# A change to a kernel

A Trainium2 kernel in raw Bass. Each change is traced through the code before it is run; then its result is given, and at the end why.

## The inputs

From the reference program:

~~~python
D_MODEL = 1024
BATCH = 1
SEQ = 256
DEPTH = 2
N_MIXERS = 2
N_SELF_HEADS = 12
N_MEM_HEADS = 4
HEAD_DIM = 64
SELF_WIDTH = N_SELF_HEADS * HEAD_DIM
MEM_WIDTH = N_MEM_HEADS * HEAD_DIM
MIX_WIDTH = SELF_WIDTH + MEM_WIDTH
N_MEM = 256
D_FF = -(-8 * D_MODEL // (3 * 256)) * 256
FOX_Q_BLOCK = 128
MOBA_BLOCK = 256
MOBA_TOPK = 3
MOBA_Q_CHUNK = 32
N_FOX_LAYERS = (DEPTH + 1) // 2
N_MOBA_LAYERS = DEPTH // 2
FOX_PROJ = 3 * SELF_WIDTH + N_SELF_HEADS + MEM_WIDTH
MOBA_PROJ = 3 * SELF_WIDTH + MEM_WIDTH
NEG = -1e30
RMS_EPS = 1e-6
DEPTH_2 = 1
CHUNK = 64
Q_BLOCK = 128
EPS = 1e-6
MLA_HEADS = 8
QK_NOPE = 64
QK_ROPE = 32
QK_HEAD = QK_NOPE + QK_ROPE
V_HEAD = 64
Q_LORA = 256
KV_LORA = 128
ROPE_THETA = 10000.0
LRU_WIDTH = 1024
LRU_BLOCKS = 8
LRU_BW = LRU_WIDTH // LRU_BLOCKS
CONV_WIDTH = 4
LRU_C = 8.0
PEER_HEADS = 8
N_KEYS = 128
N_EXPERTS = N_KEYS * N_KEYS
PEER_DKEY = 256
PEER_HALF = PEER_DKEY // 2
PEER_TOPK = 16
TOKEN_BLOCK = 128
_drawn_inputs = setup_inputs
def setup_inputs(seed=0):
    out = dict(first_inputs(seed))
    for name, value in second_inputs(seed + 1).items():
        if name != "x":
            out[name + "_2"] = value
    return out
def setup_inputs(seed=0):
    import zlib
    import numpy as np
    out = dict(_drawn_inputs(seed))
    spreads = {}
    factors = {'norm_mix': 3.374,
     'norm_mem': 8.0,
     'b_ada_2': 2.693,
     'norm1_g_2': 8.0,
     'q_a_norm_g_2': 8.0,
     'kv_a_norm_g_2': 8.0,
     'q_norm_g_2': 8.0,
     'k_norm_g_2': 8.0,
     'conv_b_2': 5.206,
     'b_rg_2': 30.474,
     'b_ig_2': 21.498,
     'norm2_g_2': 44.634}
    for name, (base, spread) in spreads.items():
        noise = np.random.default_rng([zlib.crc32(name.encode()), seed]).standard_normal(out[name].shape)
        drawn = base * np.exp(spread * noise) if base else spread * noise
        out[name] = __import__('jax').numpy.asarray(drawn.astype(out[name].dtype))
    for name, factor in factors.items():
        out[name] = (out[name] * factor).astype(out[name].dtype)
    return out
~~~

## The kernel

This version passes the check below. Parts that the changes do not touch are left out, as marked.

~~~python
from contextlib import ExitStack
import numpy as np
import concourse.bass as bass
from concourse import mybir
P = 128
T = 256
NB = T // P
D = 1024
KC = D // P
FF = 2816
NF = FF // P
HEADS = 12
ITEMS = 32
DH = 64
QKH = 96
NOPE, ROPE = 64, 32
MH = 8
LAG = 3
RING = 6
ADA_SLOTS = 3
ADA_FF0 = ADA_SLOTS * (NF - 4) // 2
SPLITS = 3
DMAU = 2
EXPK = 16
GROUPS = 16
# ... lines 26 to 32 stand in the diff
LRU_C = 8.0
F32 = mybir.dt.float32
F32R = mybir.dt.float32r
U32 = mybir.dt.uint32
I32 = mybir.dt.int32
ALU = mybir.AluOpType
ACT = mybir.ActivationFunctionType
AXX = mybir.AxisListType.X
LAYER_TILES = [21, 20]
PAIRS = 4
FUSED = (("qm", 0, 0), ("qm", 1, 1), ("q", 0, 1), ("k", 0, 1), ("v", 0, 1), ("v", 1, 0),
         ("q", 1, 1), ("k", 1, 1), ("q", 2, 1), ("k", 2, 1), ("v", 2, 0), ("v", 3, 0),
         ("q", 3, 1), ("k", 3, 1), ("q", 4, 1), ("k", 4, 1), ("v", 4, 0), ("v", 5, 0),
         ("q", 5, 1), ("k", 5, 1), ("wo", 0, 1), ("wo", 1, 1)) + tuple(("wo", c, 0) for c in range(2, KC))
FREE_STEPS = (5, 10, 11, 17)
PAIR_ORDER = (6, 7, 0, 1, 2, 3, 4, 5)
HELD = 3
EARLY = 6
FQ_BANK = 1
NORM_BANK = 3
ROPE_BANK = 6
WARM = 6
STARTING = 13
PROJ_UNITS = [33, 32]
LAYER_AT = [0, PROJ_UNITS[0] + 3 * NF]
FUSED_AT = [LAYER_AT[0] + 5, LAYER_AT[1] + 4]
def stream_order():
    order = []
    for layer in range(2):
        at, gate = LAYER_AT[layer], 1 - layer
        first = {"q": at + 4 + gate, "k": at + 10 + gate, "v": at + 16 + gate, "qm": at + 22 + gate, "wo": at + 24 + gate}
        order += list(range(at, at + 4 + gate))
        order += [first[kind] + c for kind, c, _ in FUSED]
        order += list(range(at + PROJ_UNITS[layer], at + PROJ_UNITS[layer] + 3 * NF))
    order += list(range(LAT_AT, WA_AT))
    order += [WA_AT + 3 * pair for pair in range(4)]
    order += [WA_AT + 3 * pair + 1 + o for pair in range(4) for o in range(2)]
    order += list(range(WO2_AT, N_UNITS))
    return order
def tile_banks(layer):
    names = [("km", 0), ("km", 1), ("vm", 1)] + [("gate", 0)] * (1 - layer)
    names += [(kind, c) for kind, c, _ in FUSED if kind != "v" or c % 2]
    return {name: a % 4 for a, name in enumerate(names)}
# ... lines 76 to 124 left out
CONST = {}
_at = 0
for _name, _n in (("ident", P), ("ones", T), ("causal", T), ("chunked", T), ("dist", T),
                  ("pick", HEADS * P), ("iota", 16), ("freq", 16)):
    CONST[_name] = _at
    _at += _n
N_CONST = _at
def two_blocks(nc, wstream, x_t, mem_t, cols, const, head_gains, c_rows, positions, w_krope, w_uq, w_ukv,
               w_rg, w_ig, sub_keys, w_ada, expert_u, expert_v, out):
    with ExitStack() as ctx:
# ... lines 135 to 141 left out
        ring = sb("ring", [P, RING * D])
# ... lines 143 to 158 left out
        attn = sb("attn", [P, 4 * KC * T])
        QT = attn[:, 0:2048].rearrange("p (c t) -> p c t", c=KC)
        KT = attn[:, 4096:6144].rearrange("p (c t) -> p c t", c=KC)
        V = attn[:, 6144:8192].rearrange("p (b e) -> p b e", b=NB)
        HT = attn[:, 2048:4096].rearrange("p (c t) -> p c t", c=KC)
# ... lines 164 to 167 left out
        late = sb("late", [P, 8192])
        LG = late[:, 4096:6144].rearrange("p (c t) -> p c t", c=KC)
        MN = late[:, 6144:8192].rearrange("p (c t) -> p c t", c=KC)
# ... lines 171 to 178 left out
        ada_parts = [ada[:, 0:D], ada[:, D:2 * D], late[:, 5120:6144]]
# ... lines 180 to 194 left out
        con = sb("con", [P, N_CONST])
        col = sb("col", [P, N_COLS])
        gains = sb("gains", [P, 2, QKH])
        cs = late[:, 4096:5120]
        pos_i = sb("pos_i", [P, NB], I32)
        wkr = sb("wkr", [P, KC, ROPE])
        wuq = latw[:, 0:2 * MH * QKH].rearrange("p (k e) -> p k e", k=2)
        wukv = latw[:, 2 * MH * QKH:]
        HL, = beneath("heads_lo", [P, 1, KC, T])
        wrg = sb("wrg", [P, KC, P])
        wig = sb("wig", [P, KC, P])
        key_split, = beneath("key_split", [P, 1, 2 * D])
        subk = sb("subk", [P, 16, NKEYS])
        RS = sb("RS", [P, T])
        RM = sb("RM", [P, T])
        mod = sb("mod", [P, 48])
        adat = sb("adat", [P, ADA_SLOTS])
        spare = sb("spare", [P, 1])
        blank = sb("blank", [P, P])
        gs1 = sb("gs1", [P, 8])
        gs2 = sb("gs2", [P, 8])
        nmax = sb("nmax", [P, 8])
        ssum = sb("ssum", [P, 8])
        rsum = sb("rsum", [P, 8])
        FY, FG, FT, FQ = (mid[:, a * T:(a + 1) * T] for a in range(16, 20))
        MG = [latw[:, c * T:(c + 1) * T] for c in range(10)]
        MG += [w[:, 2 * c:2 * c + 2, :].rearrange("p c t -> p (c t)") for w in (wrg, wig) for c in range(4)][:6]
        Y = attn[:, 4096:6144].rearrange("p (c t) -> p c t", c=KC)
        DG = soft[:, 0:2 * T]
        two_sums = sb("two_sums", [P, KC, 2])
        roots = sb("roots", [P, 6, NB])
        gsf = sb("gsf", [P, 8])
        lat_shift = sb("lat_shift", [P, 6])
        query_shift = sb("query_shift", [P, 6])
        KR = sb("KR", [P, NB, 2, ROPE])
        ang = sb("ang", [P, 8, 32])
        hs8 = sb("hs8", [P, 4, 16])
        spl = sb("spl", [P, 5, 8])
        QQ = [(ada if j < 8 else latw)[:, (j % 8) * T:(j % 8 + 1) * T] for j in range(16)]
        S = mid[:, 0:4096]
        side = [attn[:, 2048 + a * D:2048 + (a + 1) * D] for a in range(2)]
        side += [late[:, 4096 + a * D:4096 + (a + 1) * D] for a in range(4)]
        side += [mid[:, 2048 + a * D:2048 + (a + 1) * D] for a in range(2)]
        side += [MEM[:, 4 * a:4 * a + 4, :].rearrange("p c t -> p (c t)") for a in range(2)]
# ... lines 239 to 248 stand in the diff
        EQ = soft[:, KC * 2 * (P + 1):KC * 2 * (P + 1) + 2 * T]
        PROD = tk[:, 1536:2048]
        pk_i = sb("pk_i", [P, 112], U32)
        idx = sb("idx", [P, 3, EXPK], U32)
        dot = sb("dot", [P, 2, EXPK])
        gel = sb("gel", [P, 8])
        wts = sb("wts", [P, 8])
        gexp = sb("gexp", [P, 2, 20])
        prob = sb("prob", [P, 2, EXPK])
        best2 = sb("best2", [P, 2, EXPK])
        ident = con[:, CONST["ident"]:CONST["ident"] + P]
        ones = con[:, CONST["ones"]:CONST["ones"] + T]
        causal = con[:, CONST["causal"]:CONST["causal"] + T]
        chunked = con[:, CONST["chunked"]:CONST["chunked"] + T]
        dist = con[:, CONST["dist"]:CONST["dist"] + T]
        iota16 = con[:, CONST["iota"]:CONST["iota"] + 16]
        freq = con[:, CONST["freq"]:CONST["freq"] + 16]
        def colv(name, c=0):
            return col[:, COLS[name] + c:COLS[name] + c + 1]
        PS = ctx.enter_context(nc.psum_tensor("PS", [P, 8, 512], F32))
        H2N = [PS[:, 4 + 2 * b:6 + 2 * b, :].rearrange("p a e -> p (a e)") for b in range(NB)]
        unit_landed = [sem(f"unit_landed{s}") for s in range(RING)]
        units_begun = sem("units_begun")
        hi_ready = sem("hi_ready")
        split_begun = sem("split_begun")
        mh_ready, ml_ready = sem("mh_ready"), sem("ml_ready")
        xh_ready, xl_ready = sem("xh_ready"), sem("xl_ready")
        fh_ready, fl_ready = sem("fh_ready"), sem("fl_ready")
        latent_loaded = sem("latent_loaded")
        blank_set, units_set = sem("blank_set"), sem("units_set")
        mem_landed = sem("mem_landed")
        cols_loaded, x_loaded, setup_loaded = sem("cols_loaded"), sem("x_loaded"), sem("setup_loaded")
        const_loaded = sem("const_loaded")
        ada_landed = [sem(f"ada_landed{s}") for s in range(ADA_SLOTS)]
        ada_used = sem("ada_used")
        x_updated = sem("x_updated")
        tile_for = {"act": sem("tile_for_act"), "vec": sem("tile_for_vec"), "res": sem("tile_for_residual"),
                    "std": sem("sum_for_std")}
        took = {"act": sem("act_took"), "vec": sem("vec_took"), "res": x_updated, "std": sem("std_ready")}
        residual_squared, summed = sem("residual_squared"), sem("summed")
        squared, normed, mem_normed = sem("squared"), sem("normed"), sem("mem_normed")
        vec_step, act_step = sem("vec_step"), sem("act_step")
# ... lines 291 to 322 left out
        row_landed = [sem(f"row_landed{k}") for k in range(SLOTS)]
        h2_ready = sem("h2_ready")
        diag_ready, row_used = sem("diag_ready"), sem("row_used")
# ... lines 326 to 346 left out
        def raw(u):
            return ring[:, (u % RING) * D:(u % RING + 1) * D]
# ... lines 349 to 377 left out
        def _(sp):
# ... lines 379 to 384 left out
            def load(u, a, i=None):
                sp.dma_start(ring[:, (u % RING) * D:(u % RING + 1) * D], unit_rows(a, i)).then_inc(unit_landed[u % RING], 16)
            for layer in range(2):
                at = LAYER_AT[layer]
                for u in range(at, at + PROJ_UNITS[layer]):
# ... lines 390 to 393 left out
                    if u == RING:
                        sp.dma_start(con[:], const).then_inc(const_loaded, 16)
                    if u >= RING:
                        sp.wait_ge(units_begun, u - RING + 1)
                    load(u, order[u])
                at += PROJ_UNITS[layer]
                with sp.Fori(0, 3 * NF // RING) as i:
                    for m in range(RING):
                        sp.wait_ge(units_begun, i * RING + (at + m - RING + 1))
                        load(at + m, at + m, i)
            def load_side(pair):
                for j in range(2 * pair, 2 * pair + 2):
                    sp.dma_start(side[j], unit_rows(order[SPLIT_UNITS + j])).then_inc(query_landed[pair], 16)
            for u in range(LAT_AT, SPLIT_UNITS + 16 - SIDE):
                if u == WL_AT + RING:
                    sp.wait_ge(rec_ready, KC)
                    load_side(3)
                    load_side(4)
                    load_side(1)
                if u == WO2_AT + RING:
                    sp.wait_ge(split_begun, WL_AT + 1)
                    load_side(0)
                if u == SPLIT_UNITS + RING - 1:
                    sp.wait_ge(split_begun, WO2_AT + 1)
                    load_side(2)
                sp.wait_ge(units_begun, u - RING + 1)
                load(u, order[u + SIDE] if u >= SPLIT_UNITS else order[u])
            sp.wait_ge(result_ready, 1)
            sp.dma_start(out[0], XNAT[:, 0, :]).then_inc(stored, 16)
            for g in range(2):
                sp.wait_ge(result_ready, g + 2)
                sp.dma_start(out[1][:, g * 512:(g + 1) * 512], XNAT[:, 1, g * 512:(g + 1) * 512]).then_inc(stored, 16)
            sp.wait_ge(stored, 16 * 3)
        @block.gpsimd
        def _(gp):
            gp.wait_ge(unit_landed[RING - 1], 16)
            for dst, src in ((cs, c_rows), (gains[:], head_gains), (pos_i[:], positions), (wkr[:], w_krope)):
                gp.dma_start(dst, src).then_inc(setup_loaded, 16)
            for s in range(ADA_SLOTS):
                gp.dma_start(ada_parts[s], w_ada[s]).then_inc(ada_landed[s], 16)
            with gp.Fori(1, 48 // ADA_SLOTS) as i:
                for s in range(ADA_SLOTS):
                    gp.wait_ge(ada_used, i * ADA_SLOTS + (s + 1 - ADA_SLOTS))
                    gp.dma_start(ada_parts[s],
                                 w_ada[bass.ds(i * ADA_SLOTS + s, 1)].rearrange("o p e -> (o p) e")).then_inc(ada_landed[s], 16)
            gp.wait_ge(down_done, 2 * NF)
            for dst, src in ((wuq, w_uq), (wukv, w_ukv), (wrg[:], w_rg), (wig[:], w_ig)):
# ... lines 441 to 447 stand in the diff
                    gp.wait_ge(tables_joined, 16 * JOINS)
                    gp.wait_ge(idx_ready, 1)
                elif i == EXPK // 2 or k == 0:
                    gp.wait_ge(idx_ready, n + 2)
                if i in freed_by_query:
                    gp.wait_ge(query_made, freed_by_query[i])
                if i >= SLOTS:
                    gp.wait_ge(row_used, i - SLOTS + 1)
                gp.indirect_dma_start(UV[i % SLOTS], None, expert_uv,
                                      bass.IndirectOffsetOnAxis(ap=idx[:, n % 3, k:k + 1], axis=0)
                                      ).then_inc(row_landed[i % SLOTS], 16)
            for i in range(ROWS):
                row(i)
        @block.tensor
        def _(pe):
            due, one, own = counts()
            free = {}
            made = {"act": 0, "vec": 0, "res": 0, "std": 0}
            unit = [0]
            def begin(bank):
                if bank in free:
                    pe.wait_ge(*free[bank])
            def handed(bank, by):
                made[by] += 1
                free[bank] = (took[by], made[by])
                return 1
            def slot_of(u):
                pe.wait_ge(unit_landed[u % RING], 16 * (u // RING + 1))
                return lambda k: ring[:, (u % RING) * D + k * P:(u % RING) * D + (k + 1) * P]
            def next_unit():
                unit[0] += 1
                return slot_of(unit[0] - 1)
            def tile_T(bank, by, src, waits=None):
                begin(bank)
                w = next_unit()
                for k in range(KC):
                    if waits is not None:
                        pe.wait_ge(waits, due(waits))
                    mm = pe.matmul(PS[:, bank, 0:T], w(k), src[:, k, :], start=(k == 0), stop=(k == KC - 1))
                    if k == 0:
                        mm.then_inc(units_begun, 1)
                mm.then_inc(tile_for[by], handed(bank, by))
            def split_T(out, u, i, xh, xl, hi_waits=None, lo_waits=None):
# ... lines 491 to 509 left out
            def pair_half(bank, u, half, x):
# ... lines 511 to 515 left out
                for b in range(NB):
                    for q in range(4):
                        k = 4 * half + q
                        whi, wlo = (w[:, q * T:(q + 1) * T] for w in (hi_of(u), lo_of(u)))
                        for x, w in ((xh, whi), (xh, wlo), (xl, whi)):
                            first = b == 0 and q == 0 and w is whi and x is xh
                            mm = pe.matmul(PS[:, bank, b * T:(b + 1) * T], x[:, k, b * P:(b + 1) * P], w,
                                           start=first and half == 0, stop=(k == KC - 1 and x is xl), skip_group_check=True)
                            if first:
# ... lines 525 to 539 left out
            def keep_busy(times, bank=6):
                for _ in range(times):
                    pe.matmul(PS[:, bank, 0:T], ident, ones, start=True, stop=True)
            def transpose_tile(bank, by, parts):
                begin(bank)
                for q, (src, m, n) in enumerate(parts):
                    mm = pe.transpose(PS[0:n, bank, q * P:q * P + m], src, ident[0:m, 0:m])
                mm.then_inc(tile_for[by], handed(bank, by))
            def group_scores(layer, g):
# ... lines 549 to 567 left out
                for hh, r in enumerate(rows):
                    if fox:
                        c0 = CONST["pick"] + (2 * pair + hh) * P
                        mm = pe.matmul(PS[:, 4 + hh, 0:nk], con[r, c0:c0 + P], FT[r, 0:nk], start=False, stop=True)
                        mm.then_inc(scores_ready, 1)
            def group_turn(layer, g):
# ... lines 574 to 579 left out
                for hh in range(2):
                    for kc in range(nk // P):
                        mm = pe.transpose(out[:, hh, kc * P:(kc + 1) * P], probs[:, hh, kc * P:(kc + 1) * P], ident)
# ... lines 583 to 603 left out
            def out_part(bank, u, chunks, first=False, last=False, signal=False):
                pe.wait_ge(hi_ready, u + 1)
                for w, heads in ((hi_of(u), HH), (lo_of(u), HH), (hi_of(u), HL)):
                    if first is False:
                        pe.wait_ge(units_begun, u + 1)
                    for k in chunks:
                        mm = pe.matmul(PS[:, bank, 0:T], w[:, k * P:(k + 1) * P], heads[:, k, :],
                                       start=first, stop=last and heads is HL and k == chunks[-1], skip_group_check=True)
                        if signal:
                            mm.then_inc(split_begun, 1)
                        first = signal = False
                return mm
            pair_taken = {}
            def first_block(layer):
# ... lines 618 to 637 left out
                for s, (kind, c, _) in enumerate(FUSED[:-KC]):
# ... lines 639 to 652 left out
                    if layer == 0 and (kind, c) == ("v", 0):
                        pe.wait_ge(fcum_ready, due(fcum_ready))
                        begin(FQ_BANK)
                        for b in range(NB):
                            mm = pe.transpose(PS[:, FQ_BANK, b * P:(b + 1) * P], FT[:, b * P:(b + 1) * P], ident)
# ... lines 658 to 661 left out
                for c in range(HELD):
# ... lines 663 to 666 left out
                    out_part(bank["wo", c], u, PAIR_ORDER[:EARLY], first=True, signal=c == 0)
# ... lines 668 to 675 left out
                out_part(bank["wo", HELD], out_at + HELD, PAIR_ORDER[:EARLY], first=True)
                pe.wait_ge(heads_lo, base + 16)
                for c in range(HELD + 1):
                    mm = out_part(bank["wo", c], out_at + c, PAIR_ORDER[7 if c < HELD else EARLY:], last=True, signal=c > 0)
                    mm.then_inc(tile_for["res"], handed(bank["wo", c], "res"))
                for c in range(HELD + 1, KC):
                    u = out_at + c
                    begin(bank["wo", c])
                    mm = out_part(bank["wo", c], u, PAIR_ORDER, first=True, last=True, signal=True)
                    mm.then_inc(tile_for["res"], handed(bank["wo", c], "res"))
            def feed_forward(layer):
# ... lines 687 to 702 left out
                def down(f, par, u, i, first=False, last=False):
# ... lines 704 to 707 left out
                    for o in range(KC):
                        out_o = PS[:, 4 + o // 2, (o % 2) * T:(o % 2 + 1) * T]
                        whi, wlo = (w[:, o * P:(o + 1) * P] for w in (hi_of(u), lo_of(u)))
                        mm = pe.matmul(out_o, whi, FH[:, par, :], start=first and o % 2 == 0, stop=False,
# ... lines 712 to 715 left out
                        mm = pe.matmul(out_o, whi, FL[:, par, :], start=False, stop=last, skip_group_check=True)
                        if last and o % 2 and o < KC - 1:
# ... lines 718 to 724 left out
                down(0, 0, u + 4, None, first=True)
# ... lines 726 to 730 left out
                with pe.Fori(0, (NF - 4) // 2) as i:
# ... lines 732 to 735 left out
                down(NF - 1, (NF - 1) % 2, u, None, last=True)
# ... lines 737 to 844 left out
            for c in range(KC):
# ... lines 846 to 848 left out
                pe.matmul(PS[:, at, 0:T], wrg[:, c, :], XC[:, c, :], start=True, stop=True)
                mm = pe.matmul(PS[:, at, T:2 * T], wig[:, c, :], XC[:, c, :], start=True, stop=True)
# ... lines 851 to 899 left out
                                       QQ[j][:, b * P:(b + 1) * P], subk[:, j, :], start=True, stop=True)
                mm.then_inc(tile_for["act"], handed(bank, "act"))
            def query(j):
                at = 2 + j % 2
                begin(at)
                if j < SIDE:
                    pe.wait_ge(query_landed[j // 2], 16 * 2)
                    w = side[j]
                else:
                    u = SPLIT_UNITS + j - SIDE
                    pe.wait_ge(unit_landed[u % RING], 16 * (u // RING + 1))
                    w = raw(u)
                for k in range(KC):
                    mm = pe.matmul(PS[:, at, 0:T], w[:, k * P:(k + 1) * P], XN[:, k, :], start=(k == 0), stop=(k == KC - 1))
                mm.then_inc(tile_for["act"], handed(at, "act"))
            def early_query(j, b):
                at = early_bank(j, b)
                begin(at)
                pe.wait_ge(query_landed[j // 2], 16 * 2)
                pe.wait_ge(shift_set, 1)
                for k in range(KC):
                    if j == 0 and b == 0:
                        pe.wait_ge(gained, due(gained))
                    x = (XU[:, k, 0, :], XU[:, k, 1, 0:P])[b] if j < 2 else XU[:, k, :, :]
                    n = (P + 1, P)[b] if j < 2 else 2 * P + 2
                    mm = pe.matmul(PS[:, at, 0:n], side[j][:, k * P:(k + 1) * P], x, start=(k == 0), stop=(k == KC - 1))
                mm.then_inc(query_made, handed(at, "act"))
                return made["act"]
            def scores_of(h):
                pe.wait_ge(took["act"], made["act"])
                key_scores(h, 6 + h % 2)
            def natural_h2(b):
                for g in range(2):
                    begin(4 + 2 * b + g)
                    for c in range(4):
                        mm = pe.transpose(PS[:, 4 + 2 * b + g, c * P:(c + 1) * P],
                                          XN[:, 4 * g + c, b * P:(b + 1) * P], ident)
                    mm.then_inc(h2_ready, 1)
            def weigh(i):
                n, k = i // EXPK, i % EXPK
                b = n // 8
                pe.wait_ge(row_landed[i % SLOTS], 16 * (i // SLOTS + 1))
                pe.wait_ge(diag_ready, i + 1)
# ... lines 943 to 949 stand in the diff
                mm.then_inc(row_used, 1)
            early_query(0, 0)
            chunk_sum(7)
            taken = early_query(1, 0)
            pe.wait_ge(keys_loaded, 16)
            pe.wait_ge(took["act"], taken)
            key_scores(0, 6, range(0, 1))
            early_query(0, 1)
            taken = early_query(1, 1)
            early_query(2, 0)
            early_query(3, 0)
            pe.wait_ge(normed, due(normed, KC))
            natural_h2(0)
            pe.wait_ge(took["act"], taken)
            key_scores(0, 6, range(1, 2))
            pe.wait_ge(took["act"], taken + 2)
            key_scores(1, 7)
            early_query(4, 0)
            weigh(0)
            taken = early_query(5, 0)
            for i in range(1, EARLY_ROWS):
                weigh(i)
# ... lines 972 to 985 stand in the diff
                        weigh(n * EXPK + k)
                    if k in QUERY_AT:
                        query(2 * (n + 3) + QUERY_AT.index(k))
                    if k == SCORES_AT:
# ... lines 990 to 998 stand in the diff
                    q = NATURAL_AT.index(k)
                    if q == 0:
                        pe.wait_ge(dot_ready, ROWS // 2)
                    transpose_tile(4 + q % 2, "act",
                                   [(X[:, 4 * (q % 2) + c, (q // 2) * P:(q // 2 + 1) * P], P, P) for c in range(4)])
                if k in GATE_AT:
                    g = GATE_AT.index(k)
                    pe.wait_ge(g2diag, KC)
# ... lines 1007 to 1015 stand in the diff
            act.dma_start(MEM[:], mem_t).then_inc(mem_landed, 16)
            act.dma_start(col[:], cols).then_inc(cols_loaded, 16)
            act.dma_start(X[:], x_t).then_inc(x_loaded, 16)
            act.wait_ge(blank_set, 1)
            joined = [0]
            def join_rows(i=None, m=0):
                c = joined[0] if i is None else m
                table, half = ((expert_u, slice(0, D)), (expert_v, slice(D, 2 * D)))[c % 2]
                if i is None:
                    rows = slice(c // 2 * JOIN_ROWS, (c // 2 + 1) * JOIN_ROWS)
                    joined[0] += 1
                else:
                    rows = bass.ds(i * JOIN_ROWS + joined[0] // 2 * JOIN_ROWS, JOIN_ROWS)
                act.dma_start(expert_uv[rows, half], table[rows, :]).then_inc(tables_joined, 16)
            def squares(src, chunks=KC, updated=None, dst=SQ):
                for c in range(chunks):
                    if updated is not None:
                        act.wait_ge(updated, due(updated))
                    act.activation(dst[:, c, :], src[:, c, :], ACT.Square).then_inc(squared, 1)
            def early_table(func):
                act.activation(spare[:, 0:1], col[:, 0:1], func)
            def std(bank, width, dst=RS):
                act.wait_ge(tile_for["std"], due(tile_for["std"]))
                act.activation(dst[:], PS[:, bank, 0:T], ACT.Sqrt, bias=EPS, scale=1.0 / width).then_inc(took["std"], 1)
            def split_hi(u, i=None):
                if u >= SPLIT_UNITS:
                    return
                v = 16 * (u // RING + 1)
                act.wait_ge(unit_landed[u % RING], v if i is None else i * 16 + v)
                if u >= SPLITS and not fills_wait(u):
                    act.wait_ge(split_begun, u - 1 if i is None else i * RING + (u - 1))
                act.activation(hi_of(u), raw(u), ACT.Copy).then_inc(hi_ready, 1)
            def chunks_hi(dst, src, s, done, chunks=range(KC)):
                for c in chunks:
                    act.wait_ge(s, due(s))
                    act.activation(dst[:, c, :], src[:, c, :], ACT.Copy).then_inc(done, 1)
            def take(dst, src, func=ACT.Copy, **kw):
                act.wait_ge(tile_for["act"], due(tile_for["act"]))
                act.activation(dst, src, func, **kw).then_inc(took["act"], one(took["act"]))
            def group_exps(layer, g):
                pair, b = groups[layer][g]
                nk, base = keys_of(pair, b), group_base[layer]
# ... lines 1058 to 1066 left out
            def group_turned(layer, g):
# ... lines 1068 to 1072 left out
                act.activation(two(PT, g, nk), halves(6, nk), ACT.Copy).then_inc(pt_copied, 1)
            def group_heads(layer, g):
                pair, b = groups[layer][g]
                act.wait_ge(pv_done, group_base[layer] + g + 1)
                act.activation(HH[:, pair, b * P:(b + 1) * P], PS[:, 7, 0:P], ACT.Copy).then_inc(heads_ready, 1)
            def forget_gate():
# ... lines 1079 to 1081 left out
                act.activation(FG[:], FG[:], ACT.Exp, scale=-1.0).then_inc(act_step, one(act_step))
                act.wait_ge(lam_ready, 1)
                act.activation(spl[:, 1, :], spl[:, 0, :], ACT.Exp, scale=-1.0).then_inc(act_step, one(act_step))
# ... lines 1085 to 1087 left out
            def first_block(layer):
# ... lines 1089 to 1111 left out
                for s, (kind, c, _) in enumerate(FUSED[:-KC]):
# ... lines 1113 to 1124 left out
                    if kind == "q":
                        take(QT[:, c, :], tile("q", c), scale=DH ** -0.5)
                    elif kind == "qm":
                        take(QT[:, 6 + c, :], tile("qm", c), scale=DH ** -0.5)
# ... lines 1129 to 1150 left out
                for c in range(KC):
# ... lines 1152 to 1154 left out
                    act.activation(XH[:, c, :], X[:, c, :], ACT.Copy, scale=colv(f"norm_ffn{layer}", c)).then_inc(xh_ready, 1)
# ... lines 1156 to 1158 left out
            def feed_forward(layer):
# ... lines 1160 to 1167 left out
                def product_hi(f, par, waits):
# ... lines 1169 to 1171 left out
                    act.activation(FH[:, par, :], FA[:, par, :], ACT.Copy).then_inc(fh_ready, 1)
                u = LAYER_AT[layer] + PROJ_UNITS[layer]
                if layer:
                    act.activation(WKRH, wkr[:, :, :], ACT.Copy).then_inc(rope_hi, 1)
# ... lines 1176 to 1191 left out
                with act.Fori(0, (NF - 4) // 2) as i:
# ... lines 1193 to 1229 left out
            for c in range(KC):
                act.wait_ge(x_updated, due(x_updated))
                act.activation(XGH[:, c, 0:T], X[:, c, :], ACT.Copy, scale=gsf[:, c:c + 1]).then_inc(xh_ready, 1)
# ... lines 1233 to 1236 left out
            act.activation(roots[:, 0, :], PS[:, 3, 0:2 * NB].rearrange("p (b j) -> p b j", b=NB)[:, :, 0], ACT.Sqrt,
                           bias=EPS, scale=1.0 / D).then_inc(root, 1)
            split_hi(LAT_AT + 2)
            act.wait_ge(mean_ready, 1)
            act.activation(roots[:, 3, :], roots[:, 2, :], ACT.Sqrt, bias=EPS, scale=1.0 / D).then_inc(root, 1)
            split_hi(LAT_AT + 3)
            act.wait_ge(spread, 1)
            act.activation(RM[:], PS[:, 4, 0:T], ACT.Copy).then_inc(rs_copied, 1)
# ... lines 1245 to 1249 left out
            act.activation(RS[:], PS[:, 5, 0:T], ACT.Copy).then_inc(rs_copied, 1)
# ... lines 1251 to 1256 left out
            for c in range(KC):
# ... lines 1258 to 1260 left out
                act.activation(XC[:, c, :], PS[:, bank["lx", c], 0:T], ACT.Identity, scale=colv("conv_w", 24 + c),
                               bias=colv("conv_b", c))
                act.activation(LX[:, c, 3:3 + T], PS[:, bank["lx", c], 0:T], ACT.Copy).then_inc(took["act"], one(took["act"]))
# ... lines 1264 to 1275 left out
            for b in range(NB):
                for g in range(2):
                    src = PS[:, bank["ukv", 2 * b + g], 0:512].rearrange("p (h e) -> p h e", h=4)
                    act.wait_ge(tile_for["act"], due(tile_for["act"]))
                    act.activation(QKN[:, 2 + b, g * 384:(g + 1) * 384].rearrange("p (h e) -> p h e", h=4)[:, :, 0:NOPE],
                                   src[:, :, 0:NOPE], ACT.Copy)
                    act.activation(V[:, b, g * T:(g + 1) * T].rearrange("p (h e) -> p h e", h=4),
                                            src[:, :, NOPE:P], ACT.Copy).then_inc(took["act"], one(took["act"]))
            act.wait_ge(took["act"], own(took["act"]))
            act.activation(soft[:, 0:768], QKN[:, 0, :], ACT.Square).then_inc(qk_squared, 1)
            for c in range(KC):
# ... lines 1287 to 1294 left out
                if c == 5:
                    for q in range(4):
                        act.wait_ge(hsq_ready, due(hsq_ready))
                        act.activation(hs8[:, q, 8:16], hs8[:, q, 0:8], ACT.Sqrt, bias=EPS,
                                       scale=1.0 / QKH).then_inc(hstd_ready, 1)
# ... lines 1300 to 1306 left out
            def decays(chunks):
                for c in chunks:
                    act.activation(TH[:, c, :], SQ[:, c, :], ACT.Tanh, scale=spl[:, 2, c:c + 1])
                    act.activation(SQ[:, c, :], SQ[:, c, :], ACT.Exp,
                                   scale=spl[:, 3, c:c + 1]).then_inc(decay_ready, one(decay_ready))
            before, earlier, earliest = None, None, None
            for c in range(16):
# ... lines 1314 to 1323 left out
                take(MG[c], PS[:, bank["merge", c], 0:T], ACT.Tanh, scale=0.5)
                if c < 4:
                    take((QT if c < 2 else KT)[0:QKH, 0:4, (c % 2) * P:(c % 2 + 1) * P],
                         PS[0:QKH, bank["qk", 2 * c], 0:512].rearrange("p (h e) -> p h e", h=4))
                if c == 4:
                    act.wait_ge(one_m_ready, 4)
                    act.activation(TH[:, :, :], TH[:, :, :], ACT.Sqrt).then_inc(root_ready, 1)
                if c >= 9:
                    act.wait_ge(rec_ready, due(rec_ready))
                    act.activation(RECH[:, c - 9, :], XC[:, c - 9, :], ACT.Copy).then_inc(rech_ready, 1)
                now = c - LATE_GROUPS if LATE_GROUPS <= c < LATE_GROUPS + len(groups[2]) else None
                before, earlier, earliest = now, before, earlier
            act.wait_ge(rec_ready, due(rec_ready))
            act.activation(RECH[:, KC - 1, :], XC[:, KC - 1, :], ACT.Copy).then_inc(rech_ready, 1)
            assert joined[0] == JOINS
            for j in range(4):
                split_hi(WA_AT + j + 2)
            for c in range(KC):
                split_hi(WL_AT + c + 2)
                act.wait_ge(y_ready, due(y_ready))
                act.activation(YH[:, c, :], Y[:, c, :], ACT.Copy).then_inc(yh_ready, 1)
            early_table(ACT.Sqrt)
            split_hi(WO2_AT + 2)
            for c in range(KC):
                if c < KC - 1:
                    split_hi(WO2_AT + c + 3)
                act.wait_ge(x_updated, due(x_updated))
                act.activation(SQ[:, c, :], X[:, c, :], ACT.Square).then_inc(residual_squared, 1)
                act.activation(XU[:, c, :, 0:P], X[:, c, :].rearrange("p (b t) -> p b t", b=NB), ACT.Copy,
                               scale=gs2[:, c:c + 1]).then_inc(gained, 1)
            std(7, D)
            def take_query(j):
                take(QQ[j], PS[:, 2 + j % 2, 0:T])
            def take_scores(h):
                take(S[:, h * 512:(h + 1) * 512], PS[:, 6 + h % 2, :])
            def exp_best(n):
                par = n % 2
                act.wait_ge(best_ready, n + 1)
                act.activation(gexp[:, par, 0:EXPK], best2[:, par, :], ACT.Exp, bias=gexp[:, par, 17:18],
                               accum_out=gexp[:, par, 16:17]).then_inc(gexp_ready, 1)
            def weight(i):
                n, k = i // EXPK, i % EXPK
                s = i % 8
                act.wait_ge(dot_ready, i + 1)
                act.activation(gel[:, s:s + 1], dot[:, n % 2, k:k + 1], ACT.Gelu_apprx_tanh).then_inc(gelu_ready, 1)
                if k == 0:
# ... lines 1370 to 1379 stand in the diff
                               bias=query_shift[:, j:j + 1]).then_inc(took["act"], one(took["act"]))
            for j in range(2):
                shift_query(j, slice(0, P), j + 1)
            take(S[:, 0:T], PS[:, 6, 0:T])
            exp_best(0)
            for j in range(2):
                shift_query(j, slice(P, T), j + 3)
            for c in range(KC):
                act.wait_ge(scaled, c + 1)
                act.activation(XN[:, c, :], XN[:, c, :], ACT.Identity, bias=mod[:, 24 + c:25 + c]).then_inc(normed, 1)
            for j in range(2, 4):
                shift_query(j, slice(0, T), j + 3)
            take(S[:, T:2 * T], PS[:, 6, T:2 * T])
            take_scores(1)
            weight(0)
            shift_query(4, slice(0, T), 7)
            for i in range(1, EARLY_ROWS):
                weight(i)
            shift_query(5, slice(0, T), 8)
            take_scores(2)
            for n in range(GROUPS):
                for k in range(EXPK):
                    if n or k >= EARLY_ROWS:
                        weight(n * EXPK + k)
                    if n < 5 and k - 1 in QUERY_AT:
                        take_query(2 * (n + 3) + QUERY_AT.index(k - 1))
                    if n < 5 and k - 1 == SCORES_AT:
                        take_scores(n + 3)
                    if n == 8 and k - 1 in NATURAL_AT:
                        q = NATURAL_AT.index(k - 1)
                        take(XNAT[:, q // 2, (q % 2) * 512:(q % 2 + 1) * 512], PS[:, 4 + q % 2, :])
                    if n == 8 and k - 1 in GATE_AT:
                        g = GATE_AT.index(k - 1)
                        take(G2[:, g * 512:(g + 1) * 512], PS[:, 4 + g, :])
                    if n == 0 and k == 10:
                        exp_best(1)
                    if k == (11 if n else 15) and n + 2 < GROUPS:
                        exp_best(n + 2)
        @block.vector
        def _(ve):
            due, one, own = counts()
            slopes = [2.0 ** (-8.0 * (h + 1) / HEADS) for h in range(HEADS)]
            def invert_rms(dst=RS):
# ... lines 1423 to 1447 left out
            def group_tops(layer, g):
# ... lines 1449 to 1454 left out
                if pair < 6:
                    for hh in range(2):
# ... lines 1457 to 1460 left out
                        elif layer == 0:
                            ins = ve.scalar_tensor_tensor(scores[:, hh, :], src[:, hh, :], FQ[:, b * P + h:b * P + h + 1],
                                                          causal[:, T - nk:T], ALU.add, ALU.add)
# ... lines 1464 to 1585 left out
            def feed_forward(layer):
# ... lines 1587 to 1636 left out
                if layer == 0:
                    with ve.Fori(0, loops) as i:
# ... lines 1639 to 1644 left out
                else:
                    with ve.Fori(0, (48 - ADA_FF0) // ADA_SLOTS) as i:
# ... lines 1647 to 1657 left out
                    with ve.Fori((48 - ADA_FF0) // ADA_SLOTS, loops) as i:
# ... lines 1659 to 1695 left out
            def trig(b, q):
# ... lines 1697 to 1723 left out
                last = ve.tensor_scalar(dst, dst, float(np.nextafter(np.float32(np.pi), np.float32(0))),
                                        -float(np.nextafter(np.float32(np.pi), np.float32(0))), ALU.min, ALU.max)
                if b == NB - 1 and q:
                    last.then_inc(angle_ready, one(angle_ready))
                else:
                    last.then_inc(vec_step, one(vec_step))
# ... lines 1730 to 1808 left out
            for q, r in ((0, 5), (1, 1)):
                for b in range(NB):
                    ins = ve.tensor_scalar(DG[:, q * T + b * P:q * T + (b + 1) * P], ident, roots[:, r, b:b + 1], None, ALU.mult)
# ... lines 1812 to 1976 left out
            def top_part(n, q):
# ... lines 1978 to 2023 left out
                else:
                    decode(n, q - 10, slice(0, EXPK))
# ... lines 2026 to 2067 left out
            def probabilities(n):
# ... lines 2069 to 2071 left out
                if n >= 2:
                    ve.wait_ge(diag_ready, EXPK * (n - 1))
                ve.wait_ge(topk_step, own(topk_step))
                ve.tensor_scalar(prob[:, par, :], gexp[:, par, 0:EXPK], gexp[:, par, 18:19], None,
                                 ALU.mult).then_inc(prob_ready, 1)
            def row_dot(i):
                n, k = i // EXPK, i % EXPK
                row = UV[i % SLOTS][:, 0:D]
                ve.wait_ge(row_landed[i % SLOTS], 16 * (i // SLOTS + 1))
# ... lines 2081 to 2095 left out
            for n in range(GROUPS):
# ... lines 2097 to 2100 left out
                for k in range(EXPK):
                    row_dot(n * EXPK + k)
                    if n == 0 and k == 0:
                        for q in range(6):
                            decode(0, q, slice(8, EXPK))
                    if n == 0 and k in (2, 4):
                        scale_queries(range(4 + k // 4, 5 + k // 4))
                    if n == 0 and 3 <= k < 9:
                        if k == 3:
                            ve.wait_ge(took["act"], SCORES_FROM + 3 * 2)
                        for q in range(3 * (k - 3), min(3 * (k - 2), EXPK)):
                            top_part(1, q)
                    elif n == 0 and k >= 9:
                        if k == 9:
                            ve.wait_ge(took["act"], SCORES_FROM + 3 * 3)
                        for q in range(3 * (k - 9), min(3 * (k - 8), EXPK)):
# ... lines 2117 to 2121 left out
                    if n == 1 and k < KC:
                        ve.tensor_scalar(DGATE[:, k * P:(k + 1) * P], ident, mod[:, 40 + k:41 + k], None,
# ... lines 2124 to 2126 left out
                    if n == 9 and k == 8:
                        ve.wait_ge(took["act"], FINAL_TAKEN)
                        ve.wait_ge(row_used, ROWS // 2)
# ... lines 2130 to 2132 left out
            ve.wait_ge(row_used, ROWS)
# ... lines 2134 to 2181 left out
def _constants():
# ... lines 2183 to 2185 left out
    c[:, CONST["ident"]:CONST["ident"] + P] = np.eye(P)
    c[:, CONST["ones"]:CONST["ones"] + T] = 1.0
    c[:, CONST["causal"]:CONST["causal"] + T] = np.where(k <= q, 0.0, NEG)
    c[:, CONST["chunked"]:CONST["chunked"] + T] = np.where(k // 64 <= q // 64, 0.0, NEG)
    c[:, CONST["dist"]:CONST["dist"] + T] = np.where(k <= q, k - q, NEG)
    for h in range(HEADS):
        for r in (h, DH + h):
            c[r, CONST["pick"] + h * P:CONST["pick"] + (h + 1) * P] = -1.0
    c[:, CONST["iota"]:CONST["iota"] + 16] = np.arange(16)
    power = np.power(np.float32(10000.0), np.arange(0, ROPE, 2, dtype=np.float32) / np.float32(ROPE))
    c[:, CONST["freq"]:CONST["freq"] + 16] = np.float32(1.0) / power.astype(np.float32)
# ... lines 2197 to 2232 left out
~~~

## The check

Each version is built for the chip and then run in the instruction-level simulator with its race detector on. The run must end, and the outputs must be finite and agree with the reference within bounds. A version can fail by a data race, a semaphore race, a deadlock, NaN or inf, wrong values, a read of memory that it has not written, or a refusal by the build. The simulator fills memory that was never written with NaN and refuses most reads of bytes that still belong to an earlier tile. The race detector takes semaphore waits and drains, with what follows from them, as order. Queue order serves between TensorE's matmuls and transposes, except in the row-tile case below; on another engine it does not order a compute instruction's write after an earlier compute instruction's read, whatever the distance. It also counts as data races, when nothing orders them, two engines on one PSUM bank and 32-partition quadrant, reads included; two matmuls from different row tiles of one tiling mode into one bank and quadrant; and two Pool instructions in which different Q7 cores both read or both write the same 16 partitions, the cores being counted from each operand's start partition. A wait on an engine's compute instruction covers its earlier compute instructions. Most reads of SBUF or PSUM bytes last written under another tensor's name are refused, padding included.

## Change 1, to the kernel above

~~~diff
--- before.py
+++ after.py
@@ -26,7 +26,7 @@
 ROWS = GROUPS * EXPK
 JOIN_ROWS = 256
 JOINS = 2 * 128 * 128 // JOIN_ROWS
-SLOTS = 8
+SLOTS = 9
 NKEYS = 128
 NEG = -1e30
 EPS = 1e-6
@@ -239,10 +239,11 @@
         XNAT = ring[:, 0:2048].rearrange("p (b d) -> p b d", b=NB)
         G2 = ring[:, 2048:3072]
         DGATE = soft[:, 4 * T:8 * T]
-        DIAG = wrg[:, :, :]
+        DIAG = [(wrg, wig)[k // 8][:, k % 8, :] for k in range(SLOTS)]
         expert_uv = nc.dram_tensor("expert_uv", (NKEYS * NKEYS, 2 * D), F32).ap()
-        UV = [t[:, 2 * D * s:2 * D * (s + 1)]
-              for t, s in ((attn, 0), (attn, 2), (attn, 3), (late, 0), (late, 1), (attn, 1), (late, 2), (late, 3))]
+        UV = [t[:, 2 * D * s:2 * D * (s + 1)] for t, s in ((attn, 0), (attn, 2), (attn, 3), (late, 0), (late, 1))]
+        UV += [con[:, CONST["causal"]:CONST["causal"] + 2 * D]]
+        UV += [t[:, 2 * D * s:2 * D * (s + 1)] for t, s in ((attn, 1), (late, 2), (late, 3))]
         tk = SQ[:, :, :].rearrange("p c t -> p (c t)")
         TK2, CAND, CAND2 = (tk[:, a * T:(a + 1) * T] for a in range(1, 4))
         small = tk[:, 1024:1536]
@@ -441,7 +442,7 @@
                 gp.dma_start(dst, src).then_inc(latent_loaded, 16)
             gp.wait_ge(split_begun, WA_AT)
             gp.dma_start(subk[:], sub_keys).then_inc(keys_loaded, 16)
-            freed_by_query = {5: 4, 6: 6, 7: 8}
+            freed_by_query = {6: 4, 7: 6, 8: 8}
             def row(i):
                 n, k = i // EXPK, i % EXPK
                 if i == 0:
@@ -943,7 +944,7 @@
                 for g in range(2):
                     if n % 8 == 0 and k == 0:
                         begin(2 * b + g)
-                    mm = pe.matmul(PS[:, 2 * b + g, :], DIAG[:, i % 8, :], UV[i % SLOTS][:, D + g * 512:D + (g + 1) * 512],
+                    mm = pe.matmul(PS[:, 2 * b + g, :], DIAG[i % SLOTS], UV[i % SLOTS][:, D + g * 512:D + (g + 1) * 512],
                                    start=n % 8 == 0 and k == 0, stop=n % 8 == 7 and k == EXPK - 1, skip_group_check=True)
                     if i == ROWS - 1 and g == 0:
                         mm.then_inc(half_summed, 1)
@@ -972,14 +973,19 @@
             pe.wait_ge(took["act"], taken)
             key_scores(2, 6)
             def weigh_rows(first, last):
-                with pe.Fori(0, (last - first) // SLOTS) as turn:
+                begin_at, end_at = -(-first // SLOTS) * SLOTS, last // SLOTS * SLOTS
+                for i in range(first, begin_at):
+                    weigh(i)
+                with pe.Fori(0, (end_at - begin_at) // SLOTS) as turn:
                     for m in range(SLOTS):
-                        pe.wait_ge(row_landed[m], turn * 16 + 16 * (first // SLOTS + 1))
-                        pe.wait_ge(diag_ready, turn * SLOTS + (first + m + 1))
+                        pe.wait_ge(row_landed[m], turn * 16 + 16 * (begin_at // SLOTS + 1))
+                        pe.wait_ge(diag_ready, turn * SLOTS + (begin_at + m + 1))
                         for g in range(2):
-                            mm = pe.matmul(PS[:, 2 * (first // (8 * EXPK)) + g, :], DIAG[:, m, :],
+                            mm = pe.matmul(PS[:, 2 * (first // (8 * EXPK)) + g, :], DIAG[m],
                                            UV[m][:, D + g * 512:D + (g + 1) * 512], start=False, stop=False, skip_group_check=True)
                         mm.then_inc(row_used, 1)
+                for i in range(end_at, last):
+                    weigh(i)
             for n in range(5):
                 for k in range(EXPK):
                     if n or k >= EARLY_ROWS:
@@ -990,9 +996,8 @@
                         scores_of(n + 3)
             weigh_rows(5 * EXPK, 6 * EXPK)
             natural_h2(1)
-            weigh_rows(6 * EXPK, 8 * EXPK - SLOTS)
-            for i in range(8 * EXPK - SLOTS, 8 * EXPK):
-                weigh(i)
+            weigh_rows(6 * EXPK, 8 * EXPK - 1)
+            weigh(8 * EXPK - 1)
             for k in range(EXPK):
                 weigh(8 * EXPK + k)
                 if k in NATURAL_AT:
@@ -1007,9 +1012,8 @@
                     begin(4 + g)
                     mm = pe.matmul(PS[:, 4 + g, :], ones[:, 0:P], DGATE[:, g * 512:(g + 1) * 512], start=True, stop=True)
                     mm.then_inc(tile_for["act"], handed(4 + g, "act"))
-            weigh_rows(9 * EXPK, ROWS - SLOTS)
-            for i in range(ROWS - SLOTS, ROWS):
-                weigh(i)
+            weigh_rows(9 * EXPK, ROWS - 1)
+            weigh(ROWS - 1)
         @block.scalar
         def _(act):
             due, one, own = counts()
@@ -1370,10 +1374,10 @@
                     act.wait_ge(prob_ready, n + 1)
                 act.wait_ge(gelu_ready, i + 1)
                 act.activation(wts[:, s:s + 1], gel[:, s:s + 1], ACT.Copy, scale=prob[:, n % 2, k:k + 1]).then_inc(w_ready, 1)
-                if i >= 8:
-                    act.wait_ge(row_used, i - 7)
+                if i >= SLOTS:
+                    act.wait_ge(row_used, i - SLOTS + 1)
                 act.wait_ge(w_ready, i + 1)
-                act.activation(DIAG[:, i % 8, :], ident, ACT.Copy, scale=wts[:, s:s + 1]).then_inc(diag_ready, 1)
+                act.activation(DIAG[i % SLOTS], ident, ACT.Copy, scale=wts[:, s:s + 1]).then_inc(diag_ready, 1)
             def shift_query(j, cols, at):
                 act.wait_ge(query_scaled, at)
                 act.activation(QQ[j][:, cols], QQ[j][:, cols], ACT.Identity,
~~~

### Trace

1. The diff, hunk by hunk.
- `SLOTS` goes from 8 to 9. This adds one `row_landed` semaphore and changes every `i % SLOTS` and `i // SLOTS`.
- `DIAG` becomes a list of nine [P,128] tiles: `wrg[:, 0..7, :]` and `wig[:, 0, :]`.
- `UV` gets a new entry 5, in `con` from column `CONST["causal"]`, 2*D wide. The old entries 5, 6, 7 become 6, 7, 8.
- `freed_by_query` keys move by one.
- `weigh` takes `DIAG[i % SLOTS]`.
- `weigh_rows` gets an unrolled head and tail around its `Fori`, and two of its three calls get new bounds.
- ACT's wait before the diagonal becomes `row_used >= i - SLOTS + 1`, from i = 9.

2. Columns of `con`. The order is ident 0-127, ones 128-383, causal 384-639, chunked 640-895, dist 896-1151, pick 1152-2687 (12*128 = 1536), iota 2688-2703, freq 2704-2719. Slot 5 covers 384 to 384+2048 = 2432. So ident, ones, iota and freq keep their bytes, and the end lies inside the tensor. `UV[i % SLOTS][:, D + g*512 : ...]` reaches at most 384+2048, inside the slot.

3. Are causal, chunked, dist or pick still read when row 5 lands? The Pool queue issues row 0 only after `gp.wait_ge(idx_ready, 1)`, and row 5 follows on that queue. `idx_ready` comes from the top-k code, whose decoding uses the iota columns; its increment line is left out. The mask readers shown are in `group_tops` on VectorE, and the pick reader is `pe.matmul(..., con[r, c0:c0 + P], FT[r, 0:nk], ...)` in the layer-0 scores. All belong to attention stages whose results feed the residual, the queries and then the scores that VectorE ranks. A wait on a VectorE instruction covers its earlier ones, and the PE pick matmul precedes a `scores_ready` signal consumed before that. After row 5, printed users of `con` are `ident` (DIAG, transposes, DGATE) and `ones` (gate matmul), both below 384. That closes the overwrite for the printed lines.

4. Who writes slot 5 before its first read? The indirect DMA writes it under the name `con` and increments `row_landed[5]`. VectorE reads it in `row_dot(5)` after `row_landed[5] >= 16`, and PE in `weigh(5)` after the same value plus `diag_ready`. The initial load of `con` was waited for by its earlier users. The name is the same throughout.

5. The moved slots. `UV` now reads: 0 attn0, 1 attn2, 2 attn3, 3 late0, 4 late1, 5 con, 6 attn1, 7 late2, 8 late3. Side weights 0 and 1 sit in attn 2048-4095 (slot 6), sides 2 and 3 in late 4096-6143 (slot 7), sides 4 and 5 in late 6144-8191 (slot 8). `query_made` counts in PE order: (0,0) 1, (1,0) 2, (0,1) 3, (1,1) 4, query 2 gives 5, query 3 gives 6, query 4 gives 7, query 5 gives 8. The map `{6: 4, 7: 6, 8: 8}` thus releases each region exactly after its last reader.

6. Could row 8 now lock up? At i = 8 Pool runs `elif i == EXPK // 2` (wait `idx_ready >= 2`) and then `query_made >= 8`. The second half of the indices is decoded after `row_dot(0)`, which needs only row 0. `early_query(5, 0)` follows `weigh(0)`, which needs only row 0 and `diag_ready >= 1`. Neither depends on row 8. Row 9 waits `row_used >= 1`, from `weigh(0)`. No cycle appears.

7. The ninth diagonal in `wig[:, 0, :]`. Earlier users of those bytes: the load, `pe.matmul(..., wig[:, c, :], ...)` with c = 0, and MG[14], which is `wig[:, 0:2, :]` (MG[10..13] fill `wrg`). MG[14] is taken by ACT itself, and is consumed by the merge that yields `y_ready`, which ACT awaits for each chunk. ACT writes `DIAG[8]` at i = 8 after `act.wait_ge(dot_ready, 9)`, a VectorE signal later than the merge. The PE reader of `wig` finished before its product banks were consumed. All readers are ordered ahead. HL is declared just above `wrg` and, if `beneath` overlays them, was already superseded when `wig` was loaded and used.

8. Reuse of diagonals. ACT at i writes `DIAG[i % 9]`, last read by `weigh(i-9)`. `row_used >= i - 8` means weigh 0 to i-9 have completed. For i = 9: value 1, row 0. For i = 255: 247, rows 0-246, and 255-9 = 246. Both agree.

9. Did the old wait also protect `wts` and `gel`, still eight wide? The write of `wts[s]` at i must follow the DIAG activation of i-8, on one queue that does not order a write after a read by itself. Before that write stands `act.wait_ge(gelu_ready, i + 1)`, met by an ACT instruction issued after the DIAG activation of i-1, so it covers i-8. The `gel[s]` write at i follows the wait `w_ready >= i` in the previous row, whose instruction is later than the read of `gel[s]` at i-8. The weakened `row_used` wait is not needed here.

10. Reuse of rows. Pool at i waits `row_used >= i - 8`: `weigh(i-9)` done, which itself followed DIAG and so `dot_ready` of i-9. Both readers of the old slot are behind it. Only one transfer per `row_landed` semaphore is in flight.

11. `weigh_rows(80, 96)`: begin_at = 9*9 = 81, end_at = 90. Row 80 goes through `weigh`. The loop runs once, rows 81-89, slot m = (81+m) % 9 = m; it waits 16*(9+1) = 160, and row 81 needs 16*(81//9+1) = 160; `diag_ready` 82+m. Rows 90-95 follow. The bank is 2*(80//128)+g = g, as in `weigh` with b = 0.

12. `weigh_rows(96, 127)`: begin_at 99, end_at 126. Rows 96-98, three trips for 99-125, then 126, then `weigh(127)` alone with stop. Middle trip 1: row 108, waits 16 + 16*12 = 208 = 16*(108//9+1). Correct, none missing or repeated.

13. `weigh_rows(144, 255)`: begin_at 144, end_at 252, twelve trips. Trip 0 waits 16*17 for row 144; trip 11 starts at 243 and waits 176+272 = 448 = 16*28, with 243//9+1 = 28. Tail 252-254, then 255 with `half_summed`. Bank 2+g fits b = 1. `start` is needed only at rows 0 and 128, both unrolled. Total `row_used` is 256, so `ve.wait_ge(row_used, ROWS)` is reached.

14. Operands. DIAG tiles are contiguous [128,128] fp32 in SBUF, legal for ACT output and PE stationary; slot 5 starts at an fp32 boundary. No SBUF tensor is added; one semaphore is, against the 256 on the core, of which some are reserved. Their total count is partly in unseen lines.

15. Weighing. Every index, bound and wait follows nine slots consistently. The riskiest access is the gather into `con` columns 384-2431, closed by `gp.wait_ge(idx_ready, 1)` and by iota lying at 2688. What remains is unseen readers of the masks or an unseen use of `SLOTS`. The forecast is a pass.

Verdict before the run: it passes the check (chance of passing: 89 in 100).

### Result

The version passed the check. It also gave the right result on a Trainium2 chip.

## Why change 1 passed

A near version failed with a data race:

~~~text
RaceCondition: Single-core race (core 0)
WRITE(ring) without proper synchronization with prior op WRITE(ring) that updates unit_landed3 to 688, but this WRITE only waited on unit_landed3 >= 672. Both are SDMA packets (numbered per (queue, engine) ring, over the whole run, in the order their producers registered them): prior is packets on HWDGE queue of SP (qSPDynamicHW) engines 0,1,2,3,4,5,6,7,8,9,10,11,12,13,14,15 (#264 on engine 0); current is packets on SWDGE queue 0 (qPoolDynamic) engines 0,1,2,3,4,5,6,7,8,9,10,11,12,13,14,15 (#62 on engine 0): different DMA queues, and nothing but a waited semaphore orders packets across queues. [cut]
[cut]
~~~

From that version to this one:

~~~diff
--- before.py
+++ after.py
@@ -27,5 +27,5 @@
 JOIN_ROWS = 256
 JOINS = 2 * 128 * 128 // JOIN_ROWS
-SLOTS = 10
+SLOTS = 9
 NKEYS = 128
 NEG = -1e30
@@ -243,5 +243,5 @@
         expert_uv = nc.dram_tensor("expert_uv", (NKEYS * NKEYS, 2 * D), F32).ap()
         UV = [t[:, 2 * D * s:2 * D * (s + 1)] for t, s in ((attn, 0), (attn, 2), (attn, 3), (late, 0), (late, 1))]
-        UV += [ring[:, 3 * D:5 * D], con[:, CONST["causal"]:CONST["causal"] + 2 * D]]
+        UV += [con[:, CONST["causal"]:CONST["causal"] + 2 * D]]
         UV += [t[:, 2 * D * s:2 * D * (s + 1)] for t, s in ((attn, 1), (late, 2), (late, 3))]
         tk = SQ[:, :, :].rearrange("p c t -> p (c t)")
@@ -443,5 +443,5 @@
             gp.wait_ge(split_begun, WA_AT)
             gp.dma_start(subk[:], sub_keys).then_inc(keys_loaded, 16)
-            freed_by_query = {7: 4, 8: 6, 9: 8}
+            freed_by_query = {6: 4, 7: 6, 8: 8}
             def row(i):
                 n, k = i // EXPK, i % EXPK
~~~

The easiest place to break was the ninth row slot, because a gather overwrites whatever still lands or is read there. This version puts it in `con[:, CONST["causal"]:CONST["causal"] + 2 * D]`, columns 384 to 2431. `ident` and `ones` lie below, and iota starts at 2688. No weight stream refills `con`: one `sp.dma_start(con[:], const)` fills it early. The first gather waits `gp.wait_ge(idx_ready, 1)`. That the mask and pick readers are finished by then rests partly on left-out lines; the passing run bears it out.

The near version had the same `con` slot and a tenth at `ring[:, 3 * D:5 * D]`. That covers ring slots 3 and 4, which SP still fills with query weights through `load`. The message names the pair: an SP load raising `unit_landed3` to 688 (43 loads of 16) and a Pool-queue write ordered only after 672 (42 loads). Row 5 had no wait for the last load. By the message, nothing but a waited semaphore orders packets across queues; the DMA skill page likewise gives completion semaphores as the only ordering. `query` also reads those weights from `raw(u)`, so an early gather would likely spoil them too (chip not run). Dropping the ring entry removes the pair; `SLOTS` and `freed_by_query` follow.

The trace in hindsight. The forecast was right. Steps 2 to 4 decided it, placing the new slot in `con` and ordering its overwrite and first read. Steps 8 to 13 close the remaining risks: the nine-slot waits, the `wts` and `gel` reuse that the old `row_used` wait might have guarded, and the loop bounds; all recount correctly. Steps 3 and 7 rest partly on left-out lines, the mask readers and the merge before `y_ready`. The result settles, for the simulator, step 15's unseen mask readers and unseen uses of `SLOTS`, and step 14's semaphore total.

To carry over. When a buffer is reused as a new DMA gather slot, list every earlier load that may still be landing there, and require a semaphore wait that covers the last one (on the load itself, or on a reader that waited for it) as well as its readers; the issuing queues give no order between them.
